# A change to a kernel

A Trainium2 kernel in Tile for eight cores. Each change is traced through the code before it is run; then its result is given, and at the end why.

## The inputs

From the reference program:

~~~python
D_MODEL = 1024
BATCH = 1
SEQ = 128
DEPTH = 2
DEC_BATCH = 1
DEC_SEQ = 1024
PAST_LEN = 128
GRID_W = 64
EPS = 1e-6
D_A = 512
SHORT_K = 3
EMB_DIM = 33
FILT_ORDER = 64
DECAY_TARGET = 1e-2
FAST_DECAY_PCT = 0.3
SLOW_DECAY_PCT = 1.5
MIN_DECAY = math.log(DECAY_TARGET) / SLOW_DECAY_PCT
MAX_DECAY = math.log(DECAY_TARGET) / FAST_DECAY_PCT
N_HEADS_B = 8
Q_RANK = 256
KV_RANK = 256
NOPE_DIM = 64
ROPE_DIM = 32
V_DIM = 64
ROPE_BASE = 10000.0
D_B = N_HEADS_B * V_DIM
QK_DIM = NOPE_DIM + ROPE_DIM
ATTN_SCALE = 1.0 / math.sqrt(QK_DIM)
Q_BLOCK = 128
D_C = 1024
N_GROUPS_C = 8
G_C = D_C // N_GROUPS_C
N_EVEN = (DEPTH + 1) // 2
N_ODD = DEPTH // 2
IN_E = 4 * D_A + Q_RANK + KV_RANK + ROPE_DIM + D_B
SPLIT_E = [3 * D_A, 4 * D_A, 4 * D_A + Q_RANK, 4 * D_A + Q_RANK + KV_RANK, 4 * D_A + Q_RANK + KV_RANK + ROPE_DIM]
kernel_name = 'hybrid_hyena_mla_fnet_prefix_step'
~~~

The reference program's inputs, by name, type and shape, before any split over the cores:

~~~text
x_prompt: bfloat16 [1, 128, 1024]
x_sample: bfloat16 [1, 1024, 1024]
c: bfloat16 [1, 1024]
cache_ckv: bfloat16 [1, 1, 128, 256]
cache_krope: bfloat16 [1, 1, 128, 32]
c_ctx: bfloat16 [1024]
norm_g: bfloat16 [2, 1024]
w_mod: bfloat16 [2, 1024, 3072]
b_mod: bfloat16 [2, 3072]
w_in_e: bfloat16 [1, 1024, 3104]
conv_w: bfloat16 [1, 3, 1536]
conv_b: bfloat16 [1, 1536]
filt_w1: bfloat16 [1, 33, 64]
filt_b1: bfloat16 [1, 64]
filt_w2: bfloat16 [1, 64, 64]
filt_b2: bfloat16 [1, 64]
filt_w3: bfloat16 [1, 64, 1024]
hyena_skip: bfloat16 [1, 512]
q_norm_g: bfloat16 [1, 256]
kv_norm_g: bfloat16 [1, 256]
w_uq: bfloat16 [1, 256, 768]
w_ukv: bfloat16 [1, 256, 1024]
w_out_e: bfloat16 [1, 1024, 1024]
w_in_o: bfloat16 [1, 1024, 2048]
fnet_w: bfloat16 [1, 8, 128, 128]
w_out_o: bfloat16 [1, 1024, 1024]
final_g: bfloat16 [1024]
~~~

## The kernel

This version passes the check below. Parts that the changes do not touch are left out, as marked.

~~~python
import math
import numpy as np
from concourse import mybir
import concourse.bass as bass
BF = mybir.dt.bfloat16
FH = mybir.dt.float16
F32 = mybir.dt.float32
ALU = mybir.AluOpType
ACT = mybir.ActivationFunctionType
AX = mybir.AxisListType
GROUPS = [list(range(8))]
EPS = 1e-6
SCALE = 1.0 / math.sqrt(96.0)
TWO_PI = 2.0 * math.pi
MESH = ("core_a", "core_b", "hbm")
def input_shard_spec():
    return {
        "x_sample": (None, MESH, None),
        "x_prompt": (None, MESH, None),
        "w_mod": (None, None, MESH),
        "b_mod": (None, MESH),
        "w_uq": (None, None, MESH),
        "w_ukv": (None, None, MESH),
        "fnet_w": (None, MESH, None, None),
    }
def perm128():
    p = np.arange(128)
    return 2 * (p % 64) + p // 64
def perm1024():
    return (128 * np.arange(8)[:, None] + perm128()[None, :]).reshape(-1)
def const_tables():
    t = {}
    pm = perm1024()
    pp = perm128()
    s = np.arange(1024, dtype=np.float64)
    ang = np.pi * np.outer(2 * s + 1, 2 * s + 1) / 4096.0
    ang = ang[np.ix_(pm, pm)]
    c = np.cos(ang).reshape(8, 128, 1024).transpose(1, 0, 2)
    t["dct"] = c.reshape(128, 8 * 1024).astype(np.float16)
    l = pm[:512].astype(np.float64)
    ke = 2 * np.arange(512.0)
    k = np.concatenate([ke, ke + 1])
    ang = 2 * np.pi * np.outer(l, k) / 1024.0
    fc = (np.cos(ang) / 32.0).reshape(4, 128, 1024).transpose(1, 0, 2)
    fs = (np.sin(ang) / 32.0).reshape(4, 128, 1024).transpose(1, 0, 2)
    t["fseq"] = np.stack([fc, fs], axis=1).reshape(128, 2 * 4 * 1024).astype(np.float16)
    cols = []
    off = {}
    def put(name, arr):
        arr = np.asarray(arr, dtype=np.float64)
        full = np.zeros((128, arr.shape[1]))
        full[: arr.shape[0]] = arr
        off[name] = (sum(a.shape[1] for a in cols), arr.shape[1])
        cols.append(full)
    t["ident"] = np.eye(128).astype(np.float16)
    n = np.arange(128.0)
    a128 = np.pi * np.outer(2 * n + 1, 2 * n + 1) / 512.0
    put("c128", np.cos(a128))
    put("s128", np.sin(a128))
    g = 2 * np.pi * np.outer(n, n) / 128.0
    put("pc", np.cos(g) / math.sqrt(128.0))
    put("ps", np.sin(g) / math.sqrt(128.0))
    put("gc", 0.5 * np.cos(g) / math.sqrt(128.0))
    put("gs", -0.5 * np.sin(g) / math.sqrt(128.0))
    w = np.pi * (2 * pm + 1) / 2048.0
    put("rc", (np.cos(w / 2) / 32.0).reshape(8, 128).T)
    sig = np.where(np.arange(128) < 64, 1.0, -1.0)[:, None]
    put("rs", sig * (np.sin(w / 2) / 32.0).reshape(8, 128).T)
    w = np.pi * (2 * n + 1) / 256.0
    put("rcp", (np.cos(w / 2) / 32.0).reshape(128, 1))
    put("rsp", (np.sin(w / 2) / 32.0).reshape(128, 1))
    pos = np.arange(1024)
    row, col = pos // 64, pos % 64
    inv = 10000.0 ** (-np.arange(0, 16, 2) / 16.0)
    angr = np.stack([row[:, None] * inv, col[:, None] * inv], axis=1)
    cosf = np.repeat(np.cos(angr)[:, :, None, :], 2, axis=2).reshape(1024, 32)
    sg = np.array([-1.0, 1.0])[None, None, :, None]
    sinf = (np.repeat(np.sin(angr)[:, :, None, :], 2, axis=2) * sg).reshape(1024, 32)
    tab = np.full((128, 1024), SCALE)
    tab[64:96] = SCALE * cosf[pm].T
    tab[96:128] = SCALE * sinf[pm].T
    t["rope"] = tab.astype(np.float16)
    t["blob"] = np.concatenate(cols, axis=1).astype(np.float16)
    t["off"] = off
    zs = []
    for L in (1024, 128):
        tt = np.linspace(0.0, 1.0, L)[:, None]
        ww = 2.0 * math.pi * np.arange(L)[:, None] / L
        f = np.linspace(1e-4, 15, 16)[None, :]
        zs.append(np.concatenate([tt, np.cos(f * ww), -np.sin(f * ww)], axis=1).T)
    t["z"] = np.concatenate(zs, axis=1).astype(np.float16)
    mind = math.log(1e-2) / 1.5
    maxd = math.log(1e-2) / 0.3
    deltas = np.abs(np.linspace(mind, maxd, 512))
    core = np.zeros((8, 128, 8 * 128 + 128 + 64))
    for r in range(8):
        d = deltas[64 * r : 64 * r + 64]
        for L, base, nb, order in ((1024, 0, 8, pm), (128, 1024, 1, n.astype(int))):
            tt = np.linspace(0.0, 1.0, L)
            fw = np.exp(-tt[:, None] * d)
            bw = np.zeros_like(fw)
            bw[:-1] = fw[1:]
            both = np.concatenate([fw, bw], axis=1)[order]
            core[r, :, base : base + nb * 128] = (
                both.reshape(nb, 128, 128).transpose(1, 0, 2).reshape(128, nb * 128)
            )
        own = 128 * r + pp
        core[r, :, 1152:1184] = cosf[own]
        core[r, :, 1184:1216] = sinf[own]
    t["core"] = core.astype(np.float16)
    return t
def kernel(tc, ins, outs):
    nc = tc.nc
    ins = {k: v[tuple(slice(None) for _ in v.shape)] for k, v in ins.items()}
    T = const_tables()
    off = T["off"]
    d_dct = nc.inline_tensor(T["dct"], name="k_dct")
    d_fseq = nc.inline_tensor(T["fseq"], name="k_fseq")
    d_blob = nc.inline_tensor(T["blob"], name="k_blob")
    d_ident = nc.inline_tensor(T["ident"], name="k_ident")
    d_rope = nc.inline_tensor(T["rope"], name="k_rope")
    d_z = nc.inline_tensor(T["z"], name="k_z")
    d_core = nc.inline_tensor(T["core"], name="k_core")
    pid_s = nc.sync.partition_id()
    with tc.tile_pool(name="sb", bufs=1) as sb, tc.tile_pool(
        name="ps", bufs=2, space=bass.MemoryType.PSUM
    ) as pp:
        def psB(shape, dt=F32, name="pB"):
            return pp.tile(shape, dt, name=name, tag="B", bufs=4)
        def psM(shape, dt=F32, name="pM"):
            return pp.tile(shape, dt, name=name, tag="M", bufs=4)
        CHAINS = (
            "woe oall", "dct opall", "xall0 woo0", "xall1 woo1", "wlat fseq0", "lall fseq1",
            "wmod0 mall1", "mall0 x_e", "wmod1 x_o", "farg0 farg1 on", "turn0 turn1 dft_k fo_p", "latTp onesf",
            "xT vx xa", "xh_s0 qT payu", "xh_p0 va payg", "hown sg gotu", "junk xg gotg", "z uA yT",
            "h1f uB wr yT1", "hd x1c sv xf", "habs thg ya thg1", "core x0c yRo", "vxT fo_s",
            "eo sq_e sq_o", "xs vxr t1_ks t1_s", "xp t2_ks t2_s", "hp0 ue", "cm_ks yRe", "cm_s sg1",
            "h2 dft_v PQ", "wz od", "lats latp dg1", "t1_kp t1_p", "t2_kp t2_p",
        )
        TAGS = {n: f"c{i}" for i, c in enumerate(CHAINS) for n in c.split()}
        def st(shape, dt, name, bufs=None):
            kw = {}
            if name in TAGS:
                kw["tag"] = TAGS[name]
            if bufs:
                kw["bufs"] = bufs
            return sb.tile(shape, dt, name=name, **kw)
        mm = nc.tensor.matmul
        V = nc.vector
        S = nc.scalar
        P = nc.gpsimd
        def after(one, anchor, sync=True):
            tc.add_manual_dep(
                one.ins, anchor.ins.name,
                mybir.DependencyInfo(
                    mybir.DependencyClass.Sync if sync else mybir.DependencyClass.NoSync,
                    mybir.DependencyReason.DATA,
                ),
                reason="order",
            )
            return one
        with tc.manual_schedule():
            wz = st([128, 512], FH, "wz")
            V.memset(wz[:], 0.0)
            dmy = st([128, 1], F32, "dmy")
            V.memset(dmy[:], 0.0)
            vecs = st([16, 128], BF, "vecs")
            vecn = st([24, 128], BF, "vecn")
            ident_t = st([128, 128], FH, "ident")
            xs = st([128, 1024], BF, "xs")
            xp = st([16, 1024], BF, "xp")
            wmod0 = st([128, 8, 384], BF, "wmod0")
            wmod1 = st([128, 8, 384], BF, "wmod1")
            bmod = st([2, 2, 384], BF, "bmod")
            z = st([33, 1152], FH, "z")
            fw1 = st([33, 64], BF, "fw1")
            fw2 = st([64, 64], BF, "fw2")
            fb = st([64, 2], BF, "fb")
            wm = st([128, 8, 320], BF, "wm")
            SY = nc.sync.dma_start
            wmv = ins["w_mod"].rearrange("l (k p) n -> l p k n", p=128)
            win = ins["w_in_e"][0].rearrange("(k p) n -> p k n", p=128)
            def load_wm(i):
                c0 = (512, 0, 1024, 1536, 2592)[i]
                return SY(out=wm[:, :, 64 * i : 64 * i + 64], in_=win[:, :, bass.ds(pid_s * 64 + c0, 64)])
            P.dma_start(out=ident_t[:], in_=d_ident[:, :])
            P.dma_start(out=vecs[8:16, :], in_=ins["c_ctx"].rearrange("(k p) -> k p", p=128))
            P.dma_start(out=z[:], in_=d_z[:, :])
            P.dma_start(out=fw1[:], in_=ins["filt_w1"][0])
            P.dma_start(out=fb[:, 0:1], in_=ins["filt_b1"][0].unsqueeze(1))
            P.dma_start(out=fb[:, 1:2], in_=ins["filt_b2"][0].unsqueeze(1))
            P.dma_start(out=fw2[:], in_=ins["filt_w2"][0])
            ident = ident_t[:]
            for par in range(2):
                SY(
                    out=xs[64 * par : 64 * par + 64, :],
                    in_=ins["x_sample"][0].rearrange("(j t) d -> t j d", t=2)[par],
                )
            S.activation(dmy[:], dmy[:], ACT.Tanh)
            nc.scalar.dma_start(out=vecs[0:8, :], in_=ins["c"][0].rearrange("(k p) -> k p", p=128))
            nc.scalar.dma_start(out=xp[:], in_=ins["x_prompt"][0])
            for h in range(2):
                SY(out=wmod0[:, 4 * h : 4 * h + 4], in_=wmv[0][:, 4 * h : 4 * h + 4])
            SY(out=bmod[:], in_=ins["b_mod"].partition_broadcast(2))
            for i in range(3):
                load_wm(i)
            SY(out=vecn[0:16, :], in_=ins["norm_g"].rearrange("l (k p) -> (l k) p", p=128))
            SY(out=vecn[16:24, :], in_=ins["final_g"].rearrange("(k p) -> k p", p=128))
            onesb = st([128, 128], BF, "onesb")
            V.memset(onesb[:], 1.0)
            mhalf = st([128, 2], F32, "mhalf")
            V.memset(mhalf[:], -0.5)
            epst = st([128, 1], F32, "epst")
            V.memset(epst[:], EPS)
            ones = st([128, 1], FH, "ones")
            V.memset(ones[:], 1.0)
            vb = st([16, 128], BF, "vb")
            V.memset(vb[:], 0.0)
            ckr = st([128, 128], BF, "ckr")
            V.memset(ckr[:], 0.0)
            SIN_S = TWO_PI * (1.0 - 1e-6)
            junk = st([128, 1024], BF, "junk")
            def rstd_from(ss, parts, n, tag):
                r = st([128, n], F32, f"rs_{tag}")
                e = st([128, n], F32, f"re_{tag}")
                P.tensor_tensor(out=e[0:parts], in0=ss, in1=epst[0:parts, 0:1].broadcast_to((parts, n)), op=ALU.add)
                P.tensor_tensor(out=r[0:parts], in0=e[0:parts], in1=mhalf[0:parts, 0:n], op=ALU.pow)
                return r
            def mean_sq(dst, parts, src, n):
                S.activation(junk[0:parts, 0:n], src, ACT.Square, scale=1.0 / math.sqrt(n), accum_out=dst)
            def exchange(pairs, stream):
                with tc.collective(
                    replica_groups=GROUPS, shared_outs=[d for d, *_ in pairs], sems=len(pairs), stream=stream
                ) as cc:
                    incs = [
                        cc.remote_dma_broadcast_einops(d, s_, remote_sem=cc.sems[i], **{how: pat})
                        for i, (d, s_, how, pat) in enumerate(pairs)
                    ]
                    for i, (d, *_) in enumerate(pairs):
                        cc.wait_inc(cc.sems[i], incs[i], acquire=[d])
            def warm(n, cols=512, src=None):
                pw = psM([128, 512])
                for i in range(n):
                    mm(pw[:, 0:cols], lhsT=wz[:, 0:128], rhs=wz[:, 0:cols] if src is None else src, start=True, stop=True)
            ALLG = "R p f -> S p R f"
            warm(8)
            xT = st([128, 8, 144], FH, "xT")
            ss_s = st([128, 1], F32, "ss_s0")
            mean_sq(ss_s[:], 128, xs[:], 1024)
            rs_s = rstd_from(ss_s[:], 128, 1, "s0")
            identb = st([128, 128], BF, "identb")
            V.tensor_copy(identb[:], ident)
            pv = psB([128, 16], BF)
            nc.tensor.transpose(pv[:], vecs[:], identb[0:16, 0:16])
            vT0 = st([128, 16], F32, "vT0")
            V.tensor_copy(vT0[:], pv[:])
            th0 = st([128, 16], F32, "th0")
            S.activation(th0[:], vT0[:], ACT.Tanh, scale=0.5)
            ss_p = st([128, 1], F32, "ss_p0")
            mean_sq(ss_p[0:16], 16, xp[:], 1024)
            rs_p = rstd_from(ss_p[0:16], 16, 1, "p0")
            warm(4)
            sc2 = st([128, 16], F32, "sc2")
            V.scalar_tensor_tensor(out=sc2[:], in0=th0[:], scalar=1.0, in1=vT0[:], op0=ALU.add, op1=ALU.mult)
            silc = st([128, 8, 2], FH, "silc")
            V.tensor_scalar(
                out=silc[:], in0=sc2[:].rearrange("p (c k) -> p k c", c=2), scalar1=0.5, scalar2=None, op0=ALU.mult
            )
            xh_s = st([128, 1024], FH, "xh_s0")
            V.tensor_scalar(out=xh_s[:], in0=xs[:], scalar1=rs_s[:], scalar2=None, op0=ALU.mult)
            pt = psB([128, 8, 128], FH)
            for k in range(8):
                nc.tensor.transpose(pt[:, k], xh_s[:, 128 * k : 128 * k + 128], ident)
            fbf = st([64, 2], F32, "fbf")
            V.tensor_scalar(out=fbf[:], in0=fb[:], scalar1=1.0 / TWO_PI, scalar2=None, op0=ALU.mult)
            chunks = ((0, 512), (512, 512), (1024, 128))
            h1f = st([64, 1152], FH, "h1f")
            h2 = st([64, 2, 1152], FH, "h2")
            def filt_mm(layer, w_, src):
                arg = st([64, 1153], F32, f"farg{layer}")
                P.memset(arg[:, 1152:1153], 0.0)
                for i, (c0, n) in enumerate(chunks):
                    pf = psM([64, 512])
                    mm(pf[:, 0:n], lhsT=w_[:], rhs=src[:, c0 : c0 + n], start=True, stop=True)
                    if i == 1 and layer == 0:
                        V.tensor_scalar(
                            out=arg[:, c0 : c0 + n], in0=pf[:, 0:n], scalar1=1.0 / TWO_PI,
                            scalar2=fbf[:, layer : layer + 1], op0=ALU.mult, op1=ALU.add,
                        )
                    else:
                        S.activation(
                            arg[:, c0 : c0 + n], pf[:, 0:n], ACT.Identity, scale=1.0 / TWO_PI, bias=fbf[:, layer : layer + 1]
                        )
                return arg
            def filt_turn(layer, arg):
                turn = st([64, 1152], F32, f"turn{layer}")
                V.tensor_scalar(
                    out=turn[:], in0=arg[:, 0:1152], scalar1=12582912.0, scalar2=12582912.0, op0=ALU.add, op1=ALU.subtract
                )
                V.tensor_tensor(out=arg[:, 0:1152], in0=arg[:, 0:1152], in1=turn[:], op=ALU.subtract)
            for h in range(2):
                V.tensor_copy(xT[:, 4 * h : 4 * h + 4, 0:128], pt[:, 4 * h : 4 * h + 4])
            xh_p = st([128, 1024], FH, "xh_p0")
            V.tensor_scalar(out=xh_p[0:16, :], in0=xp[:], scalar1=rs_p[0:16], scalar2=None, op0=ALU.mult)
            def mod_row(l, wmod):
                pm_ = psB([2, 384])
                for k in range(8):
                    mm(pm_[:], lhsT=silc[:, k], rhs=wmod[:, k], start=(k == 0), stop=(k == 7))
                mrow = st([2, 384], FH, f"mrow{l}")
                V.tensor_tensor(out=mrow[:], in0=pm_[:], in1=bmod[:, l], op=ALU.add)
                return mrow
            mrow0 = mod_row(0, wmod0)
            pt2 = psB([128, 8, 16], FH)
            for k in range(8):
                nc.tensor.transpose(pt2[:, k], xh_p[0:16, 128 * k : 128 * k + 128], ident[0:16, 0:16])
            V.tensor_copy(xT[:, :, 128:144], pt2[:])
            xall = [st([128, 8, 4, 144], FH, f"xall{h}") for h in range(2)]
            mall0 = st([2, 8, 384], FH, "mall0")
            gx = [
                (xall[h][:].rearrange("p r k t -> p r (k t)"), xT[:, 4 * h : 4 * h + 4].rearrange("p k t -> p (k t)"),
                 "repeat", ALLG)
                for h in range(2)
            ]
            exchange([(mall0[:], mrow0[:], "repeat", ALLG)] + gx, "x")
            arg = filt_mm(0, fw1, z)
            filt_turn(0, arg)
            S.activation(dmy[:], dmy[:], ACT.Sin)
            S.activation(h1f[:], arg[:, 0:1152], ACT.Sin, scale=SIN_S)
            pvn = psB([128, 24], BF)
            nc.tensor.transpose(pvn[:], vecn[:], identb[0:24, 0:24])
            vT = st([128, 24], F32, "vT")
            V.tensor_copy(vT[:], pvn[:])
            anti = st([128, 128], FH, "anti")
            P.tensor_copy(anti[:], ident[:, ::-1])
            xTr = st([128, 8, 144], BF, "xTr")
            ptr = psB([128, 8, 128], BF)
            for k in range(8):
                nc.tensor.transpose(ptr[:, k], xs[:, 128 * k : 128 * k + 128], identb[:])
            ptr2 = psB([128, 8, 16], BF)
            for k in range(8):
                nc.tensor.transpose(ptr2[:, k], xp[0:16, 128 * k : 128 * k + 128], identb[0:16, 0:16])
            def mcols(l, mall):
                pc = psB([128, 24, 2])
                for j in range(24):
                    mm(
                        pc[:, j], lhsT=mall[:, j // 3, (j % 3) * 128 : (j % 3) * 128 + 128], rhs=ident[0:2, 0:2],
                        start=True, stop=True,
                    )
                return pc
            def mcols2(l, pc):
                a = st([128, 2, 8], F32, f"ada_a{l}")
                sg_ = st([128, 2, 2, 8], F32, f"ada_s{l}")
                for c in range(2):
                    V.scalar_tensor_tensor(
                        out=a[:, c], in0=pc[:, 8:16, c], scalar=1.0, in1=vT[:, 8 * l : 8 * l + 8],
                        op0=ALU.add, op1=ALU.mult,
                    )
                    a_m = V.tensor_copy(sg_[:, 0, c], pc[:, 0:8, c])
                for c in range(2):
                    V.tensor_copy(sg_[:, 1, c], pc[:, 16:24, c])
                return a, sg_[:, 0], sg_[:, 1], a_m
            pc0 = mcols(0, mall0)
            warm(6)
            arg = filt_mm(1, fw2, h1f)
            warm(6)
            a0, s0, gt0, a_m = mcols2(0, pc0)
            hown = st([128, 8, 128], FH, "hown")
            for k in range(8):
                if k % 2 == 0:
                    V.tensor_scalar(
                        out=hown[:, k], in0=xT[:, k, 0:128], scalar1=a0[:, 0, k : k + 1], scalar2=s0[:, 0, k : k + 1],
# ... lines 372 to 397 left out
            def load_dct(q):
                SY(out=dct[:, 2 * q : 2 * q + 2].rearrange("p b c -> p (b c)"), in_=d_dct[:, 2048 * q : 2048 * q + 2048])
# ... lines 400 to 414 left out
            def cst(name):
                o, n = off[name]
                return blob[:, o : o + n]
            def filt_sin():
                for d in range(2):
                    S.activation(
                        h2[:, d, 0:1024].rearrange("p (b t j) -> p b t j", b=8, t=2),
                        arg[:, d : d + 1024].rearrange("p (b j t) -> p b t j", b=8, t=2),
                        ACT.Sin, scale=SIN_S,
                    )
                    S.activation(h2[:, d, 1024:1152], arg[:, 1024 + d : 1152 + d], ACT.Sin, scale=SIN_S)
            hp0 = st([128, 8, 128], FH, "hp0")
            def filt_turn1():
                V.tensor_scalar(
                    out=turn1[:], in0=arg[:, 0:1152], scalar1=12582912.0, scalar2=12582912.0, op0=ALU.add, op1=ALU.subtract
                )
# ... lines 431 to 458 left out
            def proj_mm(c0, m, h, ps=None):
                n = 512 if h < 2 else 128
                pS = (ps or psB)([128, 512])
                for k in range(8):
                    rhs = xall[k // 4][:, 4 * h : 4 * h + 4, k % 4, 0:128] if h < 2 else hp0[:, k]
                    mm(pS[0:m, 0:n], lhsT=wm[:, k, c0 : c0 + m], rhs=rhs, start=(k == 0), stop=(k == 7))
                    if k == 3 and h < 2:
                        yield pS
                yield pS
            def run(g):
                r = None
                for r in g:
                    pass
                return r
# ... lines 473 to 478 left out
            def evac_u(u, m, ps_, h):
                if h < 2:
                    return S.copy(
                        u[0:m, 1 + 512 * h : 513 + 512 * h].rearrange("p (s j t) -> p s t j", s=4, t=2),
                        ps_[0:m].rearrange("p (s t j) -> p s t j", s=4, t=2),
                    )
                return S.copy(u[0:m, 1027:1155], ps_[0:m, 0:128])
            def lat_mm(hsrc):
                pl = psB([128, 512])
                pr_ = psB([128, 32])
                for k in range(8):
                    mm(pl[:], lhsT=hsrc(k), rhs=wlat[:, k, 0:512], start=(k == 0), stop=(k == 7))
                    mm(pr_[:], lhsT=hsrc(k), rhs=wlat[:, k, 512:544], start=(k == 0), stop=(k == 7))
                return pl, pr_
            def lat_norm(pl, tag):
                ss = st([128, 2], F32, f"ss_{tag}")
                for i in range(2):
                    mean_sq(ss[:, i : i + 1], 128, pl[:, 256 * i : 256 * i + 256], 256)
                r = rstd_from(ss[:], 128, 2, f"l{tag}")
                lat = st([128, 640], FH, f"lat{tag}")
                V.memset(lat[:, 512:640], 0.0)
                return r, lat
            def lat_scale(pl, r, lat):
                for i, g in enumerate((qg, kvg)):
                    V.scalar_tensor_tensor(
                        out=lat[:, 256 * i : 256 * i + 256], in0=pl[:, 256 * i : 256 * i + 256], scalar=r[:, i : i + 1],
                        in1=g[:], op0=ALU.mult, op1=ALU.mult,
                    )
            def lat_T(lat):
                pt = psB([128, 5, 128], FH)
                for i in range(5):
                    nc.tensor.transpose(pt[:, i], lat[:, 128 * i : 128 * i + 128], ident)
                return pt
# ... lines 512 to 519 left out
            for h in range(3):
                ps_ = run(proj_mm(0, 128, h, psM))
                a_u = evac_u(uA, 128, ps_, h)
                a_first = a_first or a_u
            pl, kr32 = lat_mm(lambda k: hown[:, k])
            r_l, lat_s = lat_norm(pl, "s")
            rsw = st([128, 32], F32, "rsw")
            halves = lambda ap: ap.rearrange("p (a h n) -> p a h n", a=2, h=2)
            for h in range(2):
                V.tensor_copy(halves(rsw[:])[:, :, h], halves(kr32[:])[:, :, 1 - h])
# ... lines 530 to 556 left out
            lall = st([128, 8, 5, 128], FH, "lall")
            exchange(
                [(lall[:].rearrange("p r k t -> p r (k t)"), latT[:].rearrange("p k t -> p (k t)"), "repeat", ALLG)], "l"
            )
            for i in range(6):
# ... lines 562 to 580 left out
            def conv(u, m, d0, h):
                pS = (psB if u is uA else psM)([128, 512])
                n = 512 if h < 2 else 128
                for t in range(3):
                    if h < 2:
                        rhs = u[0:m, 512 * h + t : 512 * h + t + 512].rearrange("p (s j t) -> p s t j", s=4, t=2)
                    else:
                        rhs = u[0:m, 1026 + t : 1154 + t]
                    mm(pS[0:m, 0:n], lhsT=diag[0:m, d0 + t, 0:m], rhs=rhs, start=(t == 0), stop=(t == 2))
                return pS
# ... lines 591 to 593 left out
            for h in range(3):
# ... lines 595 to 602 left out
                )
            plp, krp = lat_mm(lambda k: hp0[:, k])
            r_p, lat_p = lat_norm(plp, "p")
            S.activation(dmy[:], dmy[:], ACT.Exp)
# ... lines 607 to 611 left out
            def vx_T():
                pvt = psB([128, 8, 2, 64], FH)
                for b in range(8):
                    nc.tensor.transpose(pvt[:, b, 0], vx[:, 128 * b : 128 * b + 128], ident[0:64, 0:64])
                for b in range(8):
                    nc.tensor.transpose(pvt[:, b, 1], vxr[:, 128 * b : 128 * b + 128], ident[0:64, 0:64])
                pvtp = psB([128, 64], FH)
                nc.tensor.transpose(pvtp[:], vx[:, 1024:1152], ident[0:64, 0:64])
                S.copy(vxT[:, 0:8], pvt[:])
                for d in range(2):
                    S.copy(vxT[:, 8, d], pvtp[:])
# ... lines 623 to 625 left out
            def lat_p_scale():
                V.tensor_copy(lat_p[:, 512 + 64 : 512 + 96], krp[:])
                lat_scale(plp, r_p, lat_p)
                V.tensor_copy(stk[:], krp[:])
                V.scalar_tensor_tensor(
                    out=stc[:], in0=plp[:, 256:512], scalar=r_p[:, 1:2], in1=kvg[:], op0=ALU.mult, op1=ALU.mult
                )
            h0 = st([64, 4], F32, "h0")
            def norms():
                for i, (b0, b1, c0) in enumerate(((0, 8, 0), (8, 9, 1024))):
                    pn = psB([64, 2])
                    nb = (b1 - b0) * 2
# ... lines 638 to 650 left out
                V.tensor_scalar(out=rn[:, 1:2], in0=rn[:, 1:2], scalar1=32.0 / 128.0, scalar2=None, op0=ALU.mult)
            def dft(src, o):
                for h in range(2):
                    po = psB([128, 4, 128])
                    for f in range(4 * h, 4 * h + 4):
                        for s_ in range(8):
                            mm(
                                po[:, f - 4 * h], lhsT=dct[:, s_, 128 * f : 128 * f + 128], rhs=src(s_),
                                start=(s_ == 0), stop=(s_ == 7),
                            )
# ... lines 661 to 663 left out
                    yield
            def dft_p(src, o):
                po = psB([128, 2, 64])
                mm(po[:, 0], lhsT=cst("c128"), rhs=src[:, 0], start=True, stop=True)
                mm(po[:, 1], lhsT=cst("s128"), rhs=src[:, 1], start=True, stop=True)
                S.copy(o[:, 0], po[:])
            def cmul(eng, o, k0, k1, nb, tag, sign):
                t1 = st([128, nb, 2, 64], FH, f"t1_{tag}")
                t2 = st([128, nb, 2, 64], FH, f"t2_{tag}")
                r = st([128, nb, 2, 64], FH, f"cm_{tag}")
                for d in range(2):
                    eng.tensor_tensor(out=t1[:, :, d], in0=o[:, :, d], in1=k0, op=ALU.mult)
                    eng.tensor_tensor(out=t2[:, :, d], in0=o[:, :, 1 - d], in1=k1, op=ALU.mult)
                    eng.tensor_tensor(
                        out=r[:, :, d], in0=t1[:, :, d], in1=t2[:, :, d],
                        op=ALU.add if (sign > 0) == (d == 0) else ALU.subtract,
                    )
                return r
            bc = lambda nm, nb: cst(nm).unsqueeze(2).broadcast_to((128, nb, 64))
            dk = st([128, 8, 2, 64], FH, "dft_k")
            dkp = st([128, 1, 2, 64], FH, "dftp_k")
            dv = st([128, 8, 2, 64], FH, "dft_v")
            dvp = st([128, 1, 2, 64], FH, "dftp_v")
            g_dk = dft(lambda s_: eo[:, s_].rearrange("p d c -> p (d c)"), dk)
            g_dv = dft(lambda s_: vxT[:, s_].rearrange("p d c -> p (d c)"), dv)
            V.tensor_copy(kT[64:96, 0:128], ccT[64:96, 2])
            qT = st([128, 1152], FH, "qT")
# ... lines 691 to 726 left out
            def values():
                for t0 in (0, 5):
                    pvv = psB([128, 5, 64])
                    for t in range(t0, t0 + 5):
                        for i in range(2):
                            lhs = ccT[:, i] if t == 0 else (lall[:, t - 1, 2 + i] if t < 9 else latTp[:, 2 + i])
                            mm(pvv[:, t - t0], lhsT=lhs, rhs=wukv[:, i, 64:128], start=(i == 0), stop=(i == 1))
                    S.copy(va[:, t0 : t0 + 5, 0:64], pvv[:])
                    yield
# ... lines 736 to 738 left out
            def neg_max(g0, g1):
                m1 = st([128, 4], F32, f"m1_{g0}")
                n = g1 - g0
                V.reduce_max(m1[:, 0:n], mx[:, g0:g1], axis=AX.X)
                V.tensor_scalar(out=nm[:, g0:g1], in0=m1[:, 0:n], scalar1=-1.0, scalar2=None, op0=ALU.mult)
            def max_row(g0, g1):
                n = g1 - g0
                pmr = psB([128, 4, 128])
                for i in range(n):
                    mm(pmr[96:97, i], lhsT=nm[:, g0 + i : g0 + i + 1], rhs=ident, start=True, stop=True, tile_position=(0, 96))
                S.copy(qT[96:97, 128 * g0 : 128 * g1].rearrange("p (a b) -> p a b", b=128), pmr[96:97, 0:n])
# ... lines 750 to 771 left out
            def gates():
                thg = st([128, 1152], FH, "thg")
                for h in range(3):
                    t0, n = 512 * h, 512 if h < 2 else 128
                    for ps_ in proj_mm(192, 128, h):
                        yield
                    c = slice(t0, t0 + n)
                    S.activation(thg[:, c], ps_[:, 0:n], ACT.Tanh, scale=0.5)
                    V.scalar_tensor_tensor(out=sg[:, c], in0=thg[:, c], scalar=1.0, in1=ps_[:, 0:n], op0=ALU.add, op1=ALU.mult)
                    yield
# ... lines 782 to 784 left out
            def attend(h):
# ... lines 786 to 790 left out
                def pv_(j, kt, pe):
                    for q in range(nq):
                        mm(
                            po[:, q], lhsT=pe[:, 128 * q : 128 * q + 128], rhs=va[:, kt],
                            start=(j == 0 and q == 0), stop=(j == len(kts) - 1 and q == nq - 1),
                        )
                for j, kt in enumerate(kts):
                    pst = psM([128, 512])
                    mm(pst[:, 0:qn], lhsT=kT[:, 128 * kt : 128 * kt + 128], rhs=qT[0:97, q0 : q0 + qn], start=True, stop=True)
                    pe = st([128, 512], FH, "pexp", bufs=3)
                    S.activation(pe[:, 0:qn], pst[:, 0:qn], ACT.Exp)
                    pend.append((j, kt, pe))
                    if len(pend) > 2:
                        pv_(*pend.pop(0))
                    yield
# ... lines 806 to 831 left out
            def weave(a, b, na=1, nb=1):
                done = object()
                while True:
                    for _ in range(na):
                        if next(a, done) is done:
                            return
                    for _ in range(nb):
                        next(b, None)
            def chain(*gs):
                for g in gs:
                    yield from g
            def chain_pairs(*gs):
                while True:
                    for g in gs:
                        next(g, None)
                    yield
            def step(f, *a):
                f(*a)
                yield
# ... lines 851 to 874 left out
            def hyena_prompt():
                pyp = psB([128, 128])
                mm(pyp[0:64], lhsT=yvp[:, 0, 0], rhs=cst("c128"), start=True, stop=False)
                mm(pyp[0:64], lhsT=yvp[:, 0, 1], rhs=cst("s128"), start=False, stop=True)
                V.scalar_tensor_tensor(
                    out=ya[:, 1024:1152], in0=pyp[0:64], scalar=rn[:, 1:2], in1=sv[:, 1024:1152], op0=ALU.mult, op1=ALU.add
                )
                V.tensor_tensor(
                    out=yT[0:64, :, 128:144], in0=ya[:, 1024:1152].rearrange("p (r t) -> p r t", r=8),
                    in1=xg[:, 1024:1152].rearrange("p (r t) -> p r t", r=8), op=ALU.mult,
                )
            lat_p_scale()
            pqk = prompt_qk()
            def dk_and_prompt():
                for i, _ in enumerate(g_dk):
                    yield
                    if i in (0, 2, 4):
                        next(pqk, None)
            fill0 = chain(step(vx_T), dk_and_prompt())
            weave(maxima(0, 4), fill0)
            run(fill0)
            dft_p(eo[:, 8], dkp)
            kf = cmul(P, dk, bc("rc", 8), bc("rs", 8), 8, "ks", 1)
            kfp = cmul(P, dkp, bc("rcp", 1), bc("rsp", 1), 1, "kp", 1)
            after(load_wm(3), a_q0)
            load_wm(4)
            woe = st([128, 8, 1024], BF, "woe")
            for h in range(2):
                SY(
                    out=woe[64 * h : 64 * h + 64],
                    in_=ins["w_out_e"][0, 512 * h : 512 * h + 512].rearrange("(s p) n -> p s n", p=64),
                )
            SY(out=wmod1[:], in_=wmv[1])
            wino = ins["w_in_o"][0].rearrange("(k p) n -> p k n", p=128)
            wio = []
            for i, wname in enumerate(("wu", "wg")):
                w_ = st([128, 8, 1024], BF, wname)
                for h in range(2):
                    SY(out=w_[:, 4 * h : 4 * h + 4], in_=wino[:, 4 * h : 4 * h + 4, 1024 * i : 1024 * i + 1024])
                wio.append(w_)
            fnw = st([128, 128], BF, "fnw")
            SY(out=fnw[:], in_=ins["fnet_w"][0, 0])
            fseq = [st([128, 4, 1024], FH, "fseq0")]
            SY(out=fseq[0][:].rearrange("p b c -> p (b c)"), in_=d_fseq[:, 0:4096])
            run(pqk)
            SY(out=outs[2][0, 0], in_=stc[:])
            SY(out=outs[3][0, 0], in_=stk[:])
            fill = chain(g_dv, step(dft_p, vxT[:, 8], dvp), norms(), gates())
            vals = values()
            next(vals, None)
            max_row(0, 4)
            next(fill, None)
            next(vals, None)
            weave(maxima(8, 9), fill)
            next(fill, None)
            att0 = chain(attend(0), attend(2))
            weave(maxima(4, 8), chain_pairs(att0, fill))
            max_row(8, 9)
            max_row(4, 8)
            xg = st([64, 1152], FH, "xg")
            wr = st([64, 1024], FH, "wr")
            ya = st([64, 1152], FH, "ya")
            yv = cmul(V, dv, kf[:, :, 0], kf[:, :, 1], 8, "s", -1)
            yvp = cmul(V, dvp, kfp[:, :, 0], kfp[:, :, 1], 1, "p", -1)
            weave(fill, att0)
            run(att0)
            att1 = attend(1)
            for _ in range(2):
                next(att1, None)
            mrow1 = mod_row(1, wmod1)
            V.tensor_tensor(out=xg[:], in0=x0c[:], in1=sg[0:64, :], op=ALU.mult)
            attend2(0)
            attend2(2)
            hyena_prompt()
            weave(inverse(yv), att1)
            run(att1)
            attend2(1)
            mall1 = st([2, 8, 384], FH, "mall1")
            exchange([(mall1[:], mrow1[:], "repeat", ALLG)], "m")
            fseq.append(st([128, 4, 1024], FH, "fseq1"))
            SY(out=fseq[1][:].rearrange("p b c -> p (b c)"), in_=d_fseq[:, 4096:8192])
            woo = [st([128, 4, 1024], BF, f"woo{h}") for h in range(2)]
            woov = ins["w_out_o"][0].rearrange("(k p) n -> p k n", p=128)
            for h in range(2):
                SY(out=woo[h][:], in_=woov[:, 4 * h : 4 * h + 4])
            def late_small():
                pc1 = mcols(1, mall1)
                pab = psB([128, 2, 128])
                mm(pab[:, 0], lhsT=cst("gc"), rhs=fnw[:], start=True, stop=True)
                mm(pab[:, 1], lhsT=cst("gs"), rhs=fnw[:], start=True, stop=True)
                AB = st([128, 2, 128], FH, "AB")
                r = mcols2(1, pc1)
                V.tensor_copy(AB[:], pab[:])
                return r, AB
            def out_proj(y_t, w_t, gates_, res, tag, scaled, meantime):
                yR = st([128, 8, 144], FH, f"yR{tag}")
                x_ = st([128, 8, 144], F32, f"x_{tag}")
                sq = st([128, 8, 144], BF, f"sq_{tag}")
                exchange([(yR[:], y_t[:], "rearrange", "R p S f -> S p R f")], "y" + tag)
                meantime()
                for f0 in (0, 3, 6):
                    n = min(3, 8 - f0)
                    po = psB([128, 3, 144])
                    for i in range(n):
                        f = f0 + i
                        for s_ in range(8):
                            mm(po[:, i], lhsT=w_t(s_, f), rhs=yR[:, s_], start=(s_ == 0), stop=(s_ == 7))
                    for i in range(n):
                        f = f0 + i
                        for c, sl in ((0, slice(0, 128)), (1, slice(128, 144))):
                            V.scalar_tensor_tensor(
                                out=x_[:, f, sl], in0=po[:, i, sl], scalar=gates_[:, c, f : f + 1], in1=res[:, f, sl],
                                op0=ALU.mult, op1=ALU.add,
                            )
                        scaled(x_, f)
                    S.activation(sq[:, f0 : f0 + n], x_[:, f0 : f0 + n], ACT.Square, scale=1.0 / 32.0)
                return x_, sq
            xa = st([128, 8, 146], FH, "xa")
            L1 = {}
            def between():
                (L1["a"], L1["s"], L1["g"], _), L1["AB"] = late_small()
                V.tensor_copy(xa[:, :, 144:146], L1["s"].rearrange("p c k -> p k c"))
            def scaled1(x_, f):
                for c, sl in ((0, slice(0, 128)), (1, slice(128, 144))):
                    if f % 2:
                        S.mul(xa[:, f, sl], x_[:, f, sl], L1["a"][:, c, f : f + 1])
                    else:
                        P.tensor_scalar(out=xa[:, f, sl], in0=x_[:, f, sl], scalar1=L1["a"][:, c, f : f + 1], scalar2=None, op0=ALU.mult)
            x1, sq1 = out_proj(yT, lambda s_, f: woe[:, s_, 128 * f : 128 * f + 128], gt0, xTr, "e", scaled1, between)
            rr1 = st([128, 2], F32, "rr1")
            V.memset(rr1[:], 1.0)
            pmc = psB([128, 2])
            for lo, n, c in ((0, 128, 0), (128, 16, 1)):
                for f in range(8):
                    mm(pmc[0:n, c : c + 1], lhsT=sq1[:, f, lo : lo + n], rhs=onesb[:, 0:1], start=(f == 0), stop=(f == 7))
                V.tensor_copy(rr1[0:n, c : c + 1], pmc[0:n, c : c + 1])
            rs1 = rstd_from(rr1[:], 128, 2, "x1")
            dg1 = st([128, 144], F32, "dg1")
            V.tensor_scalar(out=dg1[:, 0:128], in0=ident, scalar1=rs1[:, 0:1], scalar2=None, op0=ALU.mult)
            V.tensor_scalar(out=dg1[:, 128:144], in0=ident[:, 0:16], scalar1=rs1[:, 1:2], scalar2=None, op0=ALU.mult)
            onesf = st([128, 128], F32, "onesf")
            P.memset(onesf[:], 1.0)
            pms = psB([128, 144])
            mm(pms[:], lhsT=onesf[:], rhs=dg1[:], start=True, stop=True)
            rst = st([128, 146], F32, "rst")
            V.memset(rst[:, 144:146], 1.0)
            V.tensor_copy(rst[:, 0:144], pms[:])
            recv = []
            for i, nm in enumerate(("u", "g")):
                pay = st([128, 8, 146], FH, f"pay{nm}")
                got = st([128, 8, 146], FH, f"got{nm}")
                for f0 in (0, 3, 6):
                    n = min(3, 8 - f0)
                    po = psB([128, 3, 146])
                    for j in range(n):
                        f = f0 + j
                        for k in range(8):
                            mm(po[:, j], lhsT=wio[i][:, k, 128 * f : 128 * f + 128], rhs=xa[:, k], start=(k == 0), stop=(k == 7))
                    V.tensor_tensor(
                        out=pay[:, f0 : f0 + n], in0=po[:, 0:n], in1=rst[:].unsqueeze(1).broadcast_to((128, n, 146)), op=ALU.mult
                    )
                exchange([(got[:], pay[:], "rearrange", "R p S f -> S p R f")], nm)
                recv.append(got)
            uR, gR = recv
            negi = st([128, 128], FH, "negi")
            V.tensor_scalar(out=negi[:], in0=ident, scalar1=-1.0, scalar2=None, op0=ALU.mult)
            ue = st([128, 2, 4, 128], FH, "ue")
            for par in range(2):
                pu = psB([128, 4, 128])
                for j in range(4):
                    mm(pu[:, j], lhsT=uR[:, j, 0:128], rhs=ident, start=True, stop=False)
                    mm(pu[:, j], lhsT=uR[:, j + 4, 0:128], rhs=ident if par == 0 else negi[:], start=False, stop=True)
                (S.copy if par else V.tensor_copy)(ue[:, par], pu[:])
            upT = st([128, 128], FH, "upT")
            P.tensor_copy(upT[:].rearrange("p (r t) -> p r t", r=8), uR[:, :, 128:144])
            pup = psB([128, 128], FH)
            nc.tensor.transpose(pup[:], upT[:], ident)
            up = st([128, 128], FH, "up")
            S.copy(up[:], pup[:])
            PQ = st([128, 2, 1152], FH, "PQ")
            for par in range(2):
                for cs in range(2):
                    po = psB([128, 512])
                    for i in range(4):
                        mm(po[:], lhsT=ue[:, par, i], rhs=fseq[cs][:, i, 512 * par : 512 * par + 512], start=(i == 0), stop=(i == 3))
                    (S.copy if cs else V.tensor_copy)(PQ[:, cs, 512 * par : 512 * par + 512], po[:])
            for cs in range(2):
                po = psB([128, 128])
                mm(po[:], lhsT=up[:], rhs=cst("pc" if cs == 0 else "ps"), start=True, stop=True)
                (S.copy if cs else V.tensor_copy)(PQ[:, cs, 1024:1152], po[:])
            for c, col, f_ in ((0, 0, 32.0), (1, 1024, math.sqrt(128.0))):
                V.scalar_tensor_tensor(
                    out=PQ[:, 0, col : col + 1], in0=uR[:, 0, 144 + c : 145 + c], scalar=f_, in1=PQ[:, 0, col : col + 1],
                    op0=ALU.mult, op1=ALU.add,
                )
            sg1 = st([128, 8, 144], FH, "sg1")
            thg1 = st([128, 8, 144], FH, "thg1")
            hb = st([128, 2], F32, "hb")
            gb = st([128, 2], F32, "gb")
            V.tensor_copy(gb[:], gR[:, 0, 144:146])
            V.tensor_scalar(out=hb[:], in0=gR[:, 0, 144:146], scalar1=0.5, scalar2=None, op0=ALU.mult)
            for c, sl in ((0, slice(0, 128)), (1, slice(128, 144))):
                S.activation(thg1[:, :, sl], gR[:, :, sl], ACT.Tanh, scale=0.5, bias=hb[:, c : c + 1])
                V.tensor_scalar(out=sg1[:, :, sl], in0=gR[:, :, sl], scalar1=gb[:, c : c + 1], scalar2=None, op0=ALU.add)
            V.scalar_tensor_tensor(out=sg1[:], in0=thg1[:], scalar=1.0, in1=sg1[:], op0=ALU.add, op1=ALU.mult)
            yT1 = st([128, 8, 144], FH, "yT1")
            for h in range(3):
                q0, qn = (512 * h, 512) if h < 2 else (1024, 128)
                po = psB([128, 512])
                for cs in range(2):
                    mm(po[:, 0:qn], lhsT=L1["AB"][:, cs], rhs=PQ[:, cs, q0 : q0 + qn], start=(cs == 0), stop=(cs == 1))
                sl = slice(64 * h, 64 * h + 64) if h < 2 else slice(128, 144)
                V.tensor_tensor(
                    out=yT1[:, :, sl], in0=po[:, 0:qn].rearrange("p (r t) -> p r t", r=8), in1=sg1[:, :, sl], op=ALU.mult
                )
            xf = st([128, 8, 144], FH, "xf")
            def scaled2(x_, f):
                if f % 2:
                    S.mul(xf[:, f], x_[:, f], vT[:, 16 + f : 17 + f])
                else:
                    P.tensor_scalar(out=xf[:, f], in0=x_[:, f], scalar1=vT[:, 16 + f : 17 + f], scalar2=None, op0=ALU.mult)
            x2, sq2 = out_proj(yT1, lambda s_, f: woo[s_ // 4][:, s_ % 4, 128 * f : 128 * f + 128], L1["g"], x1, "o", scaled2, lambda: None)
            fo = []
            for lo, n, tag in ((0, 128, "s"), (128, 16, "p")):
                po = psB([128, 8, 128], FH)
                for f in range(8):
                    nc.tensor.transpose(po[0:n, f], xf[:, f, lo : lo + n], ident)
                pr = psB([128, 1])
                for f in range(8):
                    mm(pr[0:n], lhsT=sq2[:, f, lo : lo + n], rhs=onesb[:, 0:1], start=(f == 0), stop=(f == 7))
                ss = st([128, 1], F32, f"ssf_{tag}")
                V.tensor_copy(ss[0:n], pr[0:n])
                r = rstd_from(ss[0:n], n, 1, f"f{tag}")
                o = st([128, 1024], BF, f"fo_{tag}")
                if n == 128:
                    V.tensor_scalar(out=o[:, 0:512], in0=po[:, 0:4].rearrange("p f c -> p (f c)"), scalar1=r[:], scalar2=None, op0=ALU.mult)
                    S.mul(o[:, 512:1024], po[:, 4:8].rearrange("p f c -> p (f c)"), r[:])
                else:
                    S.mul(o[0:n, :], po[0:n].rearrange("p f c -> p (f c)"), r[0:n])
                fo.append(o)
            oall = st([128, 8, 1024], BF, "oall")
            opall = st([16, 8, 1024], BF, "opall")
            exchange(
                [(oall[:], fo[0][:], "repeat", "R p f -> S p R f"), (opall[:], fo[1][0:16, :], "repeat", "R p f -> S p R f")], "o"
            )
            dst = outs[1][0].rearrange("(r j t) d -> t j r d", r=8, t=2)
            for par in range(2):
                (nc.sync if par else nc.scalar).dma_start(out=dst[par], in_=oall[64 * par : 64 * par + 64])
            nc.sync.dma_start(out=outs[0][0].rearrange("(r i) d -> i r d", r=8), in_=opall[:])
~~~

## The check

Each version is built for the chip and then run in the instruction-level simulator with its race detector on. The run must end, and the outputs must be finite and agree with the reference within bounds. A version can fail by a data race, a semaphore race, a deadlock, NaN or inf, wrong values, a read of memory that it has not written, or a refusal by the build. The simulator fills memory that was never written with NaN and refuses most reads of bytes that still belong to an earlier tile. Tile gives a tile its slot at its first write; tiles of one tag take their slots in the order in which the code first writes them, while other ready work may be reordered; a deadlock over slots is found when the kernel is built.

## Change 1, to the kernel above

~~~diff
--- before.py
+++ after.py
@@ -2,6 +2,8 @@
 import numpy as np
 from concourse import mybir
 import concourse.bass as bass
+from concourse.libnrt import PhysicalAddress
+from concourse.replica_groups import get_dma_mask_from_physical, logical_to_physical_core_id
 BF = mybir.dt.bfloat16
 FH = mybir.dt.float16
 F32 = mybir.dt.float32
@@ -238,6 +240,27 @@
                     ]
                     for i, (d, *_) in enumerate(pairs):
                         cc.wait_inc(cc.sems[i], incs[i], acquire=[d])
+            def gather_first(pairs, stream):
+                phys = lambda logical: logical_to_physical_core_id(logical, 0, trn_type="TRN2")
+                with tc.collective(
+                    replica_groups=GROUPS, shared_outs=[d for d, _ in pairs], sems=len(pairs), stream=stream
+                ) as cc:
+                    for arm in tc.SwitchCoreId([mybir.EngineType.Pool], n=128):
+                        rank = arm.logical % 8
+                        first = phys(arm.logical - rank)
+                        to = PhysicalAddress.from_phys(first, node_id=arm.pa.node_id)
+                        mask = get_dma_mask_from_physical(arm.pa.phys, first)
+                        for i, (d, src) in enumerate(pairs):
+                            cc.remote_dma(
+                                d[:, rank], src, remote_sem=cc.sems[i], pid=to.pnc, routing_id=to.rid,
+                                dma_engine_mask=mask,
+                            )
+                        if rank == 0:
+                            inc = sum(
+                                get_dma_mask_from_physical(phys(arm.logical + q), first).bit_count() for q in range(8)
+                            )
+                            for i, (d, src) in enumerate(pairs):
+                                cc.wait_inc(cc.sems[i], inc, acquire=[d])
             def warm(n, cols=512, src=None):
                 pw = psM([128, 512])
                 for i in range(n):
@@ -1114,9 +1137,7 @@
                 fo.append(o)
             oall = st([128, 8, 1024], BF, "oall")
             opall = st([16, 8, 1024], BF, "opall")
-            exchange(
-                [(oall[:], fo[0][:], "repeat", "R p f -> S p R f"), (opall[:], fo[1][0:16, :], "repeat", "R p f -> S p R f")], "o"
-            )
+            gather_first([(oall[:], fo[0][:]), (opall[:], fo[1][0:16, :])], "o")
             dst = outs[1][0].rearrange("(r j t) d -> t j r d", r=8, t=2)
             for par in range(2):
                 (nc.sync if par else nc.scalar).dma_start(out=dst[par], in_=oall[64 * par : 64 * par + 64])
~~~

### Trace

1. Hunks in order.
 - Imports: `PhysicalAddress`, `get_dma_mask_from_physical` and `logical_to_physical_core_id` are added.
 - New helper `gather_first(pairs, stream)`: a collective over `GROUPS` with one semaphore per pair, a `tc.SwitchCoreId` on Pool with 128 arms, one `remote_dma` per pair per arm, and a `wait_inc` only where `rank == 0`.
 - Call site: `exchange([... oall ..., ... opall ...], "o")` becomes `gather_first([(oall[:], fo[0][:]), (opall[:], fo[1][0:16, :])], "o")`. It touches `oall` (tag of `"woe oall"`), `opall` (tag of `"dct opall"`), `fo_s`, `fo_p` and two remote semaphores. The output DMAs below are unchanged.

2. Shapes. `oall` is [128, 8, 1024] BF, so `d[:, rank]` is [128, 1024], and `fo[0][:]` is [128, 1024] BF. `opall` is [16, 8, 1024], so `d[:, rank]` is [16, 1024], and the source `fo[1][0:16, :]` is [16, 1024]. Rank 0 writes block 0, rank 3 block 3, rank 7 block 7. The old pattern `"R p f -> S p R f"` put rank R's rows into block R of each receiver, so on the receiver the layout is the same. Each partition stays in dim 0. Shapes and indices agree.

3. Which core receives? In arm 0, `rank = 0` and `first = phys(0)`. In arm 3, `rank = 3` and `first = phys(3 - 3) = phys(0)`. In arm 7, `first = phys(0)`. In arm 127, `rank = 7` and `first = phys(120)`. `to` is built from `first`, and `pid=to.pnc, routing_id=to.rid` takes the destination from it. So for one group of eight, all eight writes go to the first core, including its own block. No write in any arm targets cores 1 to 7.

4. Semaphore arithmetic. On the first core, `inc` is the sum for q = 0..7 of `get_dma_mask_from_physical(phys(arm.logical + q), first).bit_count()`. Each sender uses `mask = get_dma_mask_from_physical(arm.pa.phys, first)`. For sender q the same function is called with that sender's physical core and the same `first`, provided `arm.pa.phys` equals `phys(arm.logical)`. Pair 0 uses `cc.sems[0]` and pair 1 `cc.sems[1]`, so the two transfers do not share a count. Could the wait be met by a subset of engines? The total equals the sum of all engines in all eight masks, if each masked engine posts one increment. The Trainium skill says that participating engines each post a +1 after their data, and only the full count means that all data landed; for the builder's remote form it does not say. The printed lines are consistent, and no smaller count is waited for.

5. Do the writes hit live bytes on the first core? The slot of `oall` held `woe`, last read by the matmuls of `out_proj(yT, lambda s_, f: woe[...], ...)`. The slot of `opall` held `dct`, read in `dft` and the inverse (partly left out). Every core declares `shared_outs=[d for d, _ in pairs]`, as in `exchange`, so a sender is tied to the receivers' readiness by the collective's opening, which is unchanged in form. Two senders write disjoint blocks of dim 1. No overlap of writes is seen.

6. Removed waits. `exchange` ran on every core `cc.wait_inc(cc.sems[i], incs[i], acquire=[d])` for both tiles. Now it stands under `if rank == 0:`. On core 0, the output DMAs are behind the acquire. On cores 1 to 7 there is no wait. Would they hang? Nothing in their arms waits for an increment that is never sent, so they fall through.

7. What do cores 1 to 7 then read? The unchanged lines are `dma_start(out=dst[par], in_=oall[64 * par : 64 * par + 64])` for par = 0 and 1, and `nc.sync.dma_start(out=outs[0][0]..., in_=opall[:])`. They are outside any switch, so every core executes them. Writers of `oall` on core 3 under that name: the only candidate is `cc.remote_dma(d[:, rank], ...)`, whose destination by step 3 is core 0. Core 3 sends block 3 away and receives nothing. The same holds for `opall`.

8. Could those bytes be legitimately filled some other way? Before `oall`, the slot was written as `woe` by `SY(out=woe[64 * h : ...])`, the weight load. Before `opall`, it was written as `dct` by `load_dct`. So on cores 1 to 7 the bytes are those of an earlier tile: weights and cosine table entries. Declaring the tile in `shared_outs` gives it the slot in the schedule, but moves no data on these cores. A read through `oall` there reaches bytes last written for `woe`, and the simulator refuses such a read. Were it let through, the outputs of those cores would be weights in place of results, or NaN where the filler remains.

9. Is the result of cores 1 to 7 perhaps unused? The output lines address full tensors on every core, and nothing printed says that only the first core's copy counts. Even then the read itself takes place in the kernel on each core, and the refusal concerns the read, not the comparison.

10. Remaining places. The sources `fo[0]` and `fo[1]` have no later writer, so the sends of cores 1 to 7 do not have a source corrupted. The Pool engine issues the DMAs without cast, BF to BF. The 128-arm switch adds code on Pool only; whether the builder objects to a wait inside one arm is not shown by any printed line.

11. Weighing. Layout, destination and counts hold on the first core. The fault met on every schedule is on cores 1 to 7: the final DMAs read `oall` and `opall`, which no instruction fills there and whose bytes are still `woe` and `dct`. Wrong values would be second, only if the read were allowed. A pass remains possible if only the first core's reads are judged. The forecast is a refused read of another tile's data.

Verdict before the run: it reads memory that it has not written, or goes out of bounds (chance of passing: 32 in 100).

### Result

The version read memory that it had not written, or went out of bounds.

~~~text
concourse.bass_interp.WorkerFailure: Worker process crashed during simulation: 2 (exit code 1), 3 (exit code 1), 4 (exit code 1), 5 (exit code 1), 6 (exit code 1), 7 (exit code 1), 8 (exit code 1)
Worker 2 raised RuntimeError: Attempt to read data for sbuf tensor oall_1936 (id: 206) accessed memory that's potentially conflicting with
- woe_874 (line 149, id: 123)
(The other workers' errors are in this exception's `raised`, and on stderr.)
~~~

## Trying a fix

Steps 7 and 8 found it. Workers 2 to 8 are the seven cores that receive nothing; Worker 2's refused read is of `oall_1936` (id: 206), over bytes of `woe_874` (line 149, id: 123). Only the receiving core should issue the output DMAs, those of `opall` included.

~~~diff
--- before.py
+++ after.py
@@ -1140,5 +1140,7 @@
             gather_first([(oall[:], fo[0][:]), (opall[:], fo[1][0:16, :])], "o")
             dst = outs[1][0].rearrange("(r j t) d -> t j r d", r=8, t=2)
-            for par in range(2):
-                (nc.sync if par else nc.scalar).dma_start(out=dst[par], in_=oall[64 * par : 64 * par + 64])
-            nc.sync.dma_start(out=outs[0][0].rearrange("(r i) d -> i r d", r=8), in_=opall[:])
+            for arm in tc.SwitchCoreId([mybir.EngineType.Pool], n=128):
+                if arm.logical % 8 == 0:
+                    for par in range(2):
+                        P.dma_start(out=dst[par], in_=oall[64 * par : 64 * par + 64])
+                    P.dma_start(out=outs[0][0].rearrange("(r i) d -> i r d", r=8), in_=opall[:])
~~~

Cores 1 to 7 no longer read `oall` or `opall`. On the first core the three DMAs follow the join and wait for the largest announced count of each semaphore. Three things could still fail: a check that judges `outs[0]` and `outs[1]` on every core, an objection to arms that issue nothing, and a wrong `inc`. The first weighs most, since cores 1 to 7 leave those outputs unwritten. Chance of passing: 62 in 100.

The patched version passed the check.

The patch cures the fault: the seven cores no longer read `oall` or `opall`, and the gather stays. The pass, not repeated on a chip, bears out `inc`, which the patch left alone, and shows that arms issuing nothing are accepted. It gives up the split of the output DMAs over `nc.sync` and `nc.scalar`, and leaves `outs[0]` and `outs[1]` unwritten on seven cores, so it serves only where the first core's copy counts.

## Why change 1 failed

The rule is the check's own: the simulator refuses most reads of bytes that still belong to an earlier tile, and it refused this one. Before the change, `exchange` pushed every block to all eight cores and each core's reads waited for them, so unconditional output DMAs were sound. On a chip (not run), seven cores of the failing version would output stale weights and likely table entries, the first core's result being untouched by this fault.

The trace in hindsight. The forecast was right, by the right cause: steps 3 and 7 decided it. Step 6 is false in "On cores 1 to 7 there is no wait": the count is announced in one arm, the join pads the others up to the largest, and the later reads wait for that; the conclusion of no hang stands. Step 8 is false for `oall` in "NaN where the filler remains": the two `woe` loads fill 64 partitions each, all of [128, 8, 1024], so no filler remains.

Step 4's doubt about `inc` is settled for the simulator, since the patched version keeps `gather_first` as it was and passed. Step 10's doubt about a wait in one arm is settled, since the failing version was already built and reached the simulator. Step 9's doubt about unused outputs is borne out: the patched version passed with seven cores writing neither `outs[0]` nor `outs[1]`. Its point that the read itself is refused held as well. Step 8's `opall` rests on left-out `load_dct` calls, and the printed message names only `oall`.

To carry over. When a broadcast to all cores becomes a gather to one, check on every other core who writes each receive buffer that unconditional later code still reads, and which earlier tile shares its slot.
